# A change to a kernel

A Trainium2 kernel in raw Bass. Each change is traced through the code before it is run; then its result is given, and at the end why.

## The inputs

From the reference program:

~~~python
D_MODEL = 1024
BATCH = 1
SEQ = 256
DEPTH = 2
HEAD_DIM = 64
MIX_WIDTH = D_MODEL
MOBA_HEADS = 6
MLSTM_HEADS = 4
SWA_Q_HEADS = 6
SWA_KV_HEADS = 2
MOBA_WIDTH = MOBA_HEADS * HEAD_DIM
MLSTM_WIDTH = MLSTM_HEADS * HEAD_DIM
SWA_Q_WIDTH = SWA_Q_HEADS * HEAD_DIM
SWA_KV_WIDTH = SWA_KV_HEADS * HEAD_DIM
MOBA_BLOCK = 256
MOBA_TOPK = 3
MOBA_Q_CHUNK = 64
MLSTM_CHUNK = 64
CONV_WIDTH = 4
SWA_WINDOW = 128
ROPE_THETA = 10000.0
D_FF = 4 * D_MODEL
NORM_EPS = 1e-6
IN_SPLITS = (MOBA_WIDTH, MOBA_WIDTH, MOBA_WIDTH, SWA_Q_WIDTH, SWA_KV_WIDTH, SWA_KV_WIDTH, 2 * MLSTM_WIDTH, MLSTM_WIDTH, MLSTM_WIDTH, MLSTM_HEADS, MLSTM_HEADS)
IN_WIDTH = sum(IN_SPLITS)
GRID_W = 64
CTX_LEN = 256
N_Q_HEADS = 8
N_KV_HEADS = 2
GQA_GROUP = N_Q_HEADS // N_KV_HEADS
ATTN_WIDTH = N_Q_HEADS * HEAD_DIM
KV_WIDTH = N_KV_HEADS * HEAD_DIM
CONV_GROUPS = 4
CONV_WIDTH_2 = CONV_GROUPS * 64
CONV_K = 3
FOURIER_GROUPS = 4
FOURIER_GROUP_DIM = 64
N_BRANCHES = 3
D_FF_2 = 4 * D_MODEL
Q_BLOCK = 128
def setup_inputs(seed=0):
    out = dict(first_inputs(seed))
    for name, value in second_inputs(seed + 1).items():
        if name != "x":
            out[name + "_2"] = value
    return out
def setup_inputs(seed=0):
    import zlib
    import numpy as np
    out = dict(_drawn_inputs(seed))
    spreads = {}
    factors = {'conv_b': 4.109,
     'igate_b': 41.654,
     'mlstm_norm': 4.577,
     'moba_q_norm': 8.0,
     'moba_k_norm': 8.0,
     'swa_q_norm': 8.0,
     'swa_k_norm': 8.0,
     'swa_sinks': 3.645,
     'ctx_2': 8.0,
     'c_ctx_2': 3.045,
     'b_mod_2': 4.688,
     'g_norm1_2': 4.441,
     'g_norm2_2': 3.526,
     'g_q_2': 8.0,
     'g_k_2': 8.0}
    for name, (base, spread) in spreads.items():
        noise = np.random.default_rng([zlib.crc32(name.encode()), seed]).standard_normal(out[name].shape)
        drawn = base * np.exp(spread * noise) if base else spread * noise
        out[name] = __import__('jax').numpy.asarray(drawn.astype(out[name].dtype))
    for name, factor in factors.items():
        out[name] = (out[name] * factor).astype(out[name].dtype)
    return out
~~~

## The kernel

This version passes the check below. Parts that the changes do not touch are left out, as marked.

~~~python
from contextlib import ExitStack
from itertools import islice
import numpy as np
import concourse.bass as bass
from concourse import mybir
F32 = mybir.dt.float32
F32R = mybir.dt.float32r
ALU = mybir.AluOpType
ACT = mybir.ActivationFunctionType
AX_X = mybir.AxisListType.X
P = 128
D = 1024
KT = D // P
S = 256
NT = S // P
DEPTH = 2
DH = 64
# ... lines 18 to 20 left out
MOBA_H, ML_H, SWA_H, SWA_KV = 6, 4, 6, 2
C_MQ, C_MV, C_SQ, C_SV = 0, 2 * MOBA_H * DH, 3 * MOBA_H * DH, 3 * MOBA_H * DH + (SWA_H + SWA_KV) * DH
# ... lines 23 to 51 left out
M_SH, M_SC, M_GT = (0, 24), (8, 32), (16, 40)
class Slot:
# ... lines 54 to 59 left out
        self.c, self.here, self.step, self.n = c, groups > 0, step, 2 * groups
# ... lines 61 to 65 left out
    def at(self, j):
# ... lines 67 to 74 left out
        self.m_in = Slot(c, 2 * (l > 0), around=l > 0)
# ... lines 76 to 85 left out
        self.p, self.layer, self.stream = p, (0, 0, 1)[p], (1, 0, 0)[p]
# ... lines 87 to 89 left out
        self.m_in = Slot(self.c, 2 * (p != 1), around=p == 0)
        self.mod_bank = 2 if mini else 0
# ... lines 92 to 100 left out
        self.src = SRC1 * DEPTH + p + mini
# ... lines 102 to 117 left out
C_AT = 6
PASSES = []
# ... lines 120 to 122 left out
NO_SLOT = Slot(0, 0)
# ... lines 124 to 128 left out
        self.q, self.stream = q, 1 if mini else q.stream
        self.src, self.t, self.norm, self.pow = ((q.src - 1, q.t - 4, q.norm - 1, q.pow - 2) if mini else
                                                 (q.src, q.t, q.norm, q.pow))
# ... lines 132 to 134 left out
NORM_STEPS = [STEPS1 * l for l in range(DEPTH)]
K_ID, K_ONE, K_TRI = 0, 128, 256
K_M = 384
# ... lines 138 to 142 left out
def shape_constants():
# ... lines 144 to 148 left out
    low = np.float32(-1e30)
# ... lines 150 to 160 left out
    for at, a in ((K_R1, ang), (K_R2, ang2)):
# ... lines 162 to 177 left out
def build(nc, a, out):
    with ExitStack() as ctx:
        at = [16512]
# ... lines 181 to 186 left out
        def sem(name):
            return ctx.enter_context(nc.semaphore(name))
# ... lines 189 to 192 left out
        X = sb("X", [P, NT, D])
        at_ah = at[0]
        AHL = sb("AHL", [P, KT, 2, S], F32R)
        AH, AL = AHL[:, :, 0, :], AHL[:, :, 1, :]
        at_yn = at[0]
        YN = sb("YN", [P, NT, D])
# ... lines 199 to 202 left out
        at[0] = at_z + 32768
# ... lines 204 to 207 left out
        CT = sb("CT", [P, K_W])
        PAR = sb("PAR", [P, 256])
        MOD = sb("MOD", [P, DEPTH, 48, 2])
# ... lines 211 to 249 left out
        PR0 = sb("PR0", [P, P], F32, at_z)
        PR1 = sb("PR1", [P, P], F32, at_z + 512)
        ROWS = sb("ROWS", [P, 512], F32, at_yn)
        ROWS4 = sb("ROWS4", [P, 512], F32, at_scratch + 2048)
        TMP = sb("TMP", [P, 2, 512], F32, at_pm)
# ... lines 255 to 268 left out
        TM = sb("TM", [P, 2, 512], F32, at_pt)
        DGB = sb("DGB", [P, 8, P], F32, at_z)
        at_end = at[0]
        at[0] = at_scratch
        CTX = sb("CTX", [P, NT, D])
# ... lines 274 to 284 left out
        at[0] = max(at_end, at[0])
        assert at[0] <= nc.sbuf_usable_end, at[0]
        IDM = CT[:, K_ID:K_ID + P]
        ONES = CT[:, K_ONE:K_ONE + P]
        TRI = CT[:, K_TRI:K_TRI + P]
        PS = ctx.enter_context(nc.psum_tensor("PS", [P, 8, 512], F32))
        s_cst = sem("constants_loaded")
# ... lines 292 to 299 left out
        s_gfree = sem("group_evacuated")
        s_ufree = sem("ubank_evacuated")
# ... lines 302 to 307 left out
        s_par = sem("params_transposed")
# ... lines 309 to 311 left out
        s_dv = sem("dve_chain")
# ... lines 313 to 327 left out
        s_src = sem("transpose_source")
        s_tp = sem("transposed")
        s_thi = sem("activation_high")
        s_tlo = sem("activation_low")
# ... lines 332 to 338 left out
        s_nb = sem("row_max")
        s_e = sem("exp_done")
        s_pt = sem("probs_transposed")
        s_pe = sem("probs_copied")
        s_o = sem("head_output")
        s_oe = sem("head_output_copied")
        s_ok = sem("first_heads_kept")
        s_oh = sem("head_output_high")
        s_ps = sem("probs_scaled")
        s_ht = sem("mlstm_h_turned")
        s_hth = sem("mlstm_h_high")
        s_htl = sem("mlstm_h_low")
        s_ske = sem("sink_in")
        s_sko = sem("sink_exp")
        s_cv = sem("conv_done")
        s_sg = sem("conv_sigmoid")
        s_lqk = sem("mlstm_qk")
        s_ga = sem("gate_abs")
        s_gl = sem("gate_log")
        s_lf = sem("log_forget")
        s_b = sem("cum_forget")
        s_dg = sem("diag_e")
        s_eb = sem("e_rows")
        s_me = sem("mlstm_exponent")
# ... lines 363 to 480 left out
            yield next(chunks)
            yield from mod_chunks(q.m_mlp)
            yield from chunks
        LP = PASSES[-1]
        NCH = LP.end
        def wide(i, j):
            return i > 0 or j > 1
        def copies(q, i, j):
            return 14 * q + 4 * i + j - 1
# ... lines 490 to 496 stand in the diff
            return norm_scale(e.q, 0, e.stream)
        def norm_scale(q, n, stream):
            return (lambda k: SCL[:, q.layer, n, k, stream:stream + 1],
                    lambda k: MOD[:, q.layer, M_SH[n] + k, stream:stream + 1])
        def pair_of(k):
            return 2 * (k - 11)
        def probs2(v, n):
            return (PMB if v // 2 % 2 else PM)[:, v % 2, 0:n]
# ... lines 505 to 508 left out
        def turned_heads(pair):
            out = PS[:, 2, S * (pair % 2):S * (pair % 2) + S]
            return out, out if pair else YN[:, 1, 640:896], AH[:, pair, :], AL[:, pair, :]
        block = ctx.enter_context(nc.Block())
        @block.sync
        def _(sp):
            for t in range(NT):
                sp.dma_start(X[:, t, :], a["x"][0, P * t:P * t + P, :]).then_inc(s_xin[t], 16)
            def const(dst, src):
                sp.dma_start(dst, src).then_inc(s_cst, 16)
            def small_parameters():
                const(PR0[64:72, :], a["c_2"].rearrange("l (k p) -> (l k) p", p=P))
                const(PR0[72:80, :], a["c_ctx_2"].rearrange("(k p) -> k p", p=P))
                const(PR0[80:112, :], a["conv_w"].rearrange("l j (k p) -> (l j k) p", p=P))
# ... lines 523 to 527 left out
            def load(c, src, kt, n):
# ... lines 529 to 531 left out
                sp.dma_start(dst, src).then_inc(s_raw[c % RAW_N], 16)
            n_row = [0]
            def rows(dst, src):
                sp.dma_start(dst, src.partition_broadcast(P)).then_inc(s_row, 16)
# ... lines 536 to 544 left out
            for l in range(DEPTH):
                for k, (src, kt, n) in enumerate(chunks1(l)):
# ... lines 547 to 553 left out
                    if c == LAYERS[-1].c_mlp:
                        sp.wait_ge(s_src, SRC1 * l + 3)
# ... lines 556 to 563 left out
        def _(pool):
# ... lines 565 to 579 left out
            pool.wait_ge(s_src, SRC1 * DEPTH - 1)
# ... lines 581 to 591 left out
        def _(act):
# ... lines 593 to 595 left out
            def link(ins):
                chain[0] += 1
                ins.then_inc(s_av, 1)
                act.wait_ge(s_av, chain[0])
            def const(dst, src):
                act.dma_start(dst, src).then_inc(s_cst, 16)
# ... lines 602 to 604 left out
            def parameters():
                act.wait_ge(s_par, 1)
# ... lines 607 to 621 left out
            def sum_squares(src, free=None, m=NO_SLOT, junk=YN, tiles=range(NT)):
                for half in range(2):
                    if half:
                        spare(m, 0)
                    if free:
                        act.wait_ge(s_gfree, free - 1 + half)
                    cols = slice(512 * half, 512 * half + 512)
                    for t in tiles:
                        out = YN[:, t, cols] if junk is YN else junk[:, 2 * (NT * half + t):2 * (NT * half + t) + 2, :]
                        last = nc.scalar.activation(out, src[:, t, cols], ACT.Square, scale=D ** -0.5,
                                                    accum_out=SSQ[:, half, t:t + 1])
                last.then_inc(s_ss, 1)
            def high(n, scale=None, shift=None, steps=range(4)):
                for s in steps:
                    act.wait_ge(s_tp, n + s - steps[0] + 1)
                    dst = AH[:, 2 * s:2 * s + 2, :]
                    if scale is None:
# ... lines 639 to 644 stand in the diff
                                                    PS[:, norm_bank(n, s), 256 * j:256 * j + 256], ACT.Identity,
                                                    scale=scale(2 * s + j),
                                                    bias=0.0 if shift is None else shift(2 * s + j))
                    if whole:
                        last.then_inc(s_thi, 1)
                    else:
                        link(last)
                        cast(dst, out).then_inc(s_thi, 1)
            def copy_group(pair, c, dst, n):
# ... lines 654 to 657 left out
            def spare(m, j):
                if m.here:
                    ahead(m.c + j)
            def rows_out(m, bank, chunks=True):
                if m.here:
                    if m.around is None:
                        act.wait_ge(s_used, m.at(m.n - 1) + 1 + HL_N)
                    else:
                        act.wait_ge(s_mset, m.around + 1)
                    cast(ROWS[:, :], PS[:, bank, :]).then_inc(s_mrow, 1)
# ... lines 668 to 670 left out
            def mlp(q, c, u, late=NO_SLOT):
                e = EARLY.get(q)
                for i in range(4):
                    for j in range(8):
# ... lines 675 to 691 left out
                        if j < 4:
                            if wide(i, j):
                                act.wait_ge(s_ufree, u + 4 * i + j + 1 + 2)
# ... lines 695 to 704 left out
            for l in range(DEPTH):
                L = LAYERS[l]
                c0, g0, u0, t0, h0 = L.c_in, GR1 * l, UC1 * l, STEPS1 * l, 12 * l
# ... lines 708 to 716 left out
                else:
                    act.wait_ge(s_gfree, g0 + 1)
# ... lines 719 to 724 left out
                    act.wait_ge(s_gfree, g0 + 2)
# ... lines 726 to 737 left out
                for k in range(8):
# ... lines 739 to 742 left out
                    if k in (1, 2):
# ... lines 744 to 752 left out
                        last.then_inc(s_ufree, 1)
                    if k == 4:
                        copy_group(1, c0 + k, Z[:, :, 0:512], 512)
                        act.wait_ge(s_gfree, g0 + 4)
                        nc.scalar.activation(QK[:, :, 0:8, :].rearrange("p t h d -> p t (h d)"),
                                             Z[:, :, 0:512], ACT.Square).then_inc(s_sqa, 1)
                    if k == 5:
                        copy_group(0, c0 + k, Z[:, :, 512:768], 256)
                        act.wait_ge(s_gfree, g0 + 5)
                        nc.scalar.activation(QK[:, :, 8:12, :].rearrange("p t h d -> p t (h d)"),
                                             Z[:, :, 512:768], ACT.Square).then_inc(s_sq, 1)
                    if k == 6:
                        act.wait_ge(s_gfree, g0 + 3)
# ... lines 766 to 769 left out
                        nc.scalar.activation(GT2[:, :, :], GT2[:, :, :], ACT.Exp, scale=-1.0).then_inc(s_exm, 1)
# ... lines 771 to 799 left out
                def mlstm_high():
                    act.wait_ge(s_ht, l + 1)
                    cast(AH[:, 3, :], PS[:, 5, 0:S]).then_inc(s_hth, 1)
                def heads_out(pair):
                    act.wait_ge(s_o, 6 * l + pair + 1 + 1)
                    col = 2 * DH * pair if pair < MOBA_H // 2 else 2 * DH * pair + DH * ML_H
# ... lines 806 to 809 left out
                def rows_kept():
                    act.wait_ge(s_used, L.m_o.at(L.m_o.n - 1) + 1 + HL_N)
# ... lines 812 to 820 left out
                act.wait_ge(s_gfree, g0 + 7)
# ... lines 822 to 829 left out
                act.wait_ge(s_gfree, g0 + 8)
# ... lines 831 to 865 left out
            def keys_out(qk, j, ctx, bank):
                act.wait_ge(s_qt2, j + 1)
                cast(KTB[:, :, S * ctx:S * ctx + S],
                     PS[:, bank, :].rearrange("p (a n) -> p a n", a=2)).then_inc(s_qc2, 1)
            def gate_diagonals(q, n, dg):
                act.wait_ge(s_modc, 12 * q.layer + 6 * n + 6)
                for k in range(8):
                    last = nc.scalar.activation(dg[:, k, :], IDM, ACT.Identity,
                                                scale=MOD[:, q.layer, M_GT[n] + k, q.stream:q.stream + 1])
                last.then_inc(s_dgb, 1)
            def gate_rows(n, banks, factor):
                act.wait_ge(s_gt, n + 1)
                for j in range(2):
                    last = nc.scalar.activation(GTB[:, 512 * j:512 * j + 512], PS[:, banks[j], :], ACT.Identity,
                                                scale=factor)
# ... lines 881 to 886 left out
            def normed_high(q, t, scale, shift):
# ... lines 888 to 892 left out
                for b in range(2):
                    if b:
                        act.wait_ge(s_tv, 3 * q.p + 1)
                    cast(AH[:, 4 * b:4 * b + 4, 128 * t:128 * t + 128],
                         TMP[:, b, :].rearrange("p (a n) -> p a n", a=4)).then_inc(s_th, 1)
            def last_high(q, scale, shift):
                for g in range(4):
# ... lines 900 to 908 left out
                    cast(AH[:, 2 * g:2 * g + 2, 128:256], part).then_inc(s_th, 1)
# ... lines 910 to 916 left out
            for q in PASSES:
                c0, g0, R = q.c_in, q.g, CTX if q.stream else X
                n = 256 if q.stream else 512
                def pair(v0):
# ... lines 921 to 927 left out
                    for v in (v0, v0 + 1):
                        h, t = head_tile(v)
                        act.wait_ge(s_r2, q.att + v + 1)
                        nc.scalar.activation(probs2(v, n), probs2(v, n), ACT.Identity,
                                             scale=RN2[:, h, t:t + 1]).then_inc(s_e2, 1)
# ... lines 933 to 961 left out
                for k in range(19):
# ... lines 963 to 965 left out
                    if k == 18:
# ... lines 967 to 970 left out
                        cast(AH[:, 2:4, :], YF[:, :, :]).then_inc(s_yh, 1)
                    if k == 0 and not q.mini:
                        act.wait_ge(s_gfree, q.g + 2)
                    if k < 3:
                        act.wait_ge(s_used, q.ck(k) + 1 + HL_N)
                        cast(UB[:, k, :, :].rearrange("p a n -> p (a n)"), PS[:, 4 + (q.u + k) % 2, :]).then_inc(s_ufree, 1)
# ... lines 977 to 982 left out
                    if k == 6:
                        copy_group(0, q.ck(k), ZN[:, :, N_K:1024], 256)
                        act.wait_ge(s_gfree, g0 + 3 + 2)
# ... lines 986 to 1021 left out
                cast(AH[:, 4:8, :], YT[:, :, :]).then_inc(s_ath, 1)
# ... lines 1023 to 1041 left out
            for half in range(2):
# ... lines 1043 to 1046 left out
                act.wait_ge(s_gfree, LP.g + GR2 - 1 + half + 2)
# ... lines 1048 to 1053 left out
        def _(dve):
            chain = [0]
            def link(ins):
                chain[0] += 1
                ins.then_inc(s_dv, 1)
                dve.wait_ge(s_dv, chain[0])
# ... lines 1060 to 1063 left out
            def split(c):
                dve.wait_ge(s_hi, NTH[c] + 1)
                n = chunk_words(c)
                tt(LO[:, c % RAW_N, 0:n], RAW[:, c % RAW_N, 0:n], HI[:, NTH[c] % HL_N, 0:n].bitcast(F32),
                   ALU.subtract).then_inc(s_lo, 1)
# ... lines 1069 to 1071 left out
            def norm(n, m, src):
# ... lines 1073 to 1075 left out
                for t in range(NT):
                    last = ts(YN[:, t, :], src[:, t, :], RS[:, t:t + 1], None, ALU.mult)
                last.then_inc(s_src, 1)
            def low(n, scale=None, shift=None, steps=range(4)):
                first = n - steps[0] if n - steps[0] in NORM_STEPS else n
                for s in steps:
                    d, bank = 2 * s, norm_bank(first, s)
                    hi = AH[:, d:d + 2, :].bitcast(F32)
                    lo = AL[:, d:d + 2, :]
                    dve.wait_ge(s_thi, n + s - steps[0] + 1)
                    full = PS[:, bank, :] if scale is None else TMP[:, s % 2, :]
                    full = full.rearrange("p (a n) -> p a n", a=2)
                    if scale is not None and shift is not None and vector_scales(s, shift):
                        for j in range(2):
                            last = ts(TMP[:, s % 2, 256 * j:256 * j + 256], PS[:, bank, 256 * j:256 * j + 256],
                                      scale(d + j), shift(d + j), ALU.mult, ALU.add)
                        link(last)
                    if scale is not None and shift is None:
                        for j in range(2):
                            last = stt(lo[:, j, :], PS[:, bank, 256 * j:256 * j + 256], scale(d + j), hi[:, j, :],
                                       ALU.mult, ALU.subtract)
# ... lines 1097 to 1102 stand in the diff
                dve.wait_ge(s_rs, m + 1)
                tt(VAR[:, :], RS[:, 0:NT], RS[:, 0:NT], ALU.mult).then_inc(s_src, 1)
            def add_last(c, q, res=X, gate=None, g=None, var=None, norm_next=False):
                cols = slice(512, 1024)
                for t in range(NT):
                    if t:
                        dve.wait_ge(s_used, c + 1 + HL_N)
                    else:
                        dve.wait_ge(s_lx, q + 1)
                    src = PS[:, 2 + t, :]
                    if gate is not None:
                        if t == 0:
                            dve.wait_ge(s_gfree, g + 2)
                        link(tt(TM[:, t, :], src, gate[:, cols], ALU.mult))
                        src = TM[:, t, :]
                    if var is None:
                        last = tt(res[:, t, cols], src, res[:, t, cols], ALU.add)
                    else:
                        last = stt(res[:, t, cols], src, var[:, t:t + 1], res[:, t, cols], ALU.mult, ALU.add)
# ... lines 1122 to 1125 left out
            def add_group(c, half, res=X, gate=None, g=None, var=None):
                dve.wait_ge(s_used, c + 1 + HL_N)
                cols = slice(512 * half, 512 * half + 512)
                src = [PS[:, 2 * half + t, :] for t in range(NT)]
                if gate is not None:
# ... lines 1131 to 1134 left out
                    src = [TM[:, t, :] for t in range(NT)]
# ... lines 1136 to 1166 left out
            def mlp(q, c, u, m, later=None):
                e = EARLY.get(q)
                for i in range(4):
                    for j in range(8):
                        if j < 4 and wide(i, j):
# ... lines 1172 to 1174 left out
                            tt(up, up, PS[:, b:b + 2, 256:512], ALU.add).then_inc(s_ufree, 1)
# ... lines 1176 to 1186 left out
                        if j < 4:
# ... lines 1188 to 1192 left out
                            else:
                                stt(U2[:, j % 2, :], PS[:, 4 + (u + j) % 2, :], 0.0, RL[:, j % 2, :], ALU.max,
                                    ALU.mult).then_inc(s_ufree, 1)
                                dve.wait_ge(s_ufree, u + 4 * i + j + 1 + 2)
                            dve.wait_ge(s_hh, 16 * q + 4 * i + j + 1)
                            tt(HIDL[:, j // 2, cols:cols + 2, :].rearrange("p a n -> p (a n)"),
                               U2[:, j % 2, :], hid.bitcast(F32), ALU.subtract).then_inc(s_hl, 1)
# ... lines 1200 to 1207 left out
            for t, (rstd, normed) in enumerate(((s_rsf, s_srcf), (s_rs, s_src))):
                dve.wait_ge(rstd, 1)
                ts(YN[:, t, :], X[:, t, :], RS[:, t:t + 1], None, ALU.mult).then_inc(normed, 1)
            dve.wait_ge(s_hif, 1)
            tt(LO[:, 0, 0:4 * LOG], RAW[:, 0, 0:4 * LOG], HI[:, 0, 0:4 * LOG].bitcast(F32), ALU.subtract).then_inc(s_lof, 1)
            dve.wait_ge(s_hi, 1)
            tt(LO[:, 0, 4 * LOG:SW], RAW[:, 0, 4 * LOG:SW], HI[:, 0, 4 * LOG:SW].bitcast(F32),
               ALU.subtract).then_inc(s_lo, 1)
# ... lines 1216 to 1218 left out
            for l in range(DEPTH):
                L = LAYERS[l]
                c0, g0, u0, t0, h0 = L.c_in, GR1 * l, UC1 * l, STEPS1 * l, 12 * l
                if l:
                    dve.wait_ge(s_rsf, l + 1)
                    ts(YN[:, 0, :], X[:, 0, :], RS[:, 0:1], None, ALU.mult).then_inc(s_srcf, 1)
# ... lines 1225 to 1227 left out
                    ts(YN[:, 1, :], X[:, 1, :], RS[:, 1:2], None, ALU.mult).then_inc(s_src, 1)
# ... lines 1229 to 1285 left out
                def gates():
                    dve.wait_ge(s_gfree, g0 + 3)
# ... lines 1288 to 1290 left out
                    stt(GT2[:, :, :], f, 0.0, GT1[:, :, :], ALU.min, ALU.subtract).then_inc(s_lf, 1)
# ... lines 1292 to 1335 left out
                dve.wait_ge(s_ufree, u0 + 2 + 2)
# ... lines 1337 to 1348 left out
                def weigh():
                    dve.wait_ge(s_mex, l + 1)
                    dve.wait_ge(s_ms3, l + 1)
                    for j in range(3):
                        for b in range(2):
                            m = ME[:, j, b:ML_H:2, :]
                            col = 256 * (j % 2)
# ... lines 1356 to 1366 left out
                def heads_low(pair):
                    dve.wait_ge(s_oh, 3 * l + pair + 1)
                    _, out, hi, lo = turned_heads(pair)
                    tt(lo, out, hi.bitcast(F32), ALU.subtract).then_inc(s_oe, 1)
                def invert(h1, n):
                    link(nc.vector.reciprocal(RIN[:, h1:h1 + n, :], SUM[:, h1:h1 + n, :]))
                def divide(h1, n):
                    col = DH * h1 if h1 < MOBA_H else DH * (h1 + ML_H)
# ... lines 1375 to 1443 left out
                tt(YN[:, :, MOBA_H * DH:(MOBA_H + ML_H) * DH], HM[:, :, :],
                   MN[:, l:l + 1, :].to_broadcast((P, NT, ML_H * DH)), ALU.mult).then_inc(s_src, 1)
# ... lines 1446 to 1456 left out
                divide(10, 2).then_inc(s_src, 1)
                split(L.c_o + 1)
                dve.wait_ge(s_hth, l + 1)
                tt(AL[:, 3, :], PS[:, 5, 0:S], AH[:, 3, :].bitcast(F32), ALU.subtract).then_inc(s_htl, 1)
# ... lines 1461 to 1522 left out
            def merged_low(q, t):
                for b in range(2):
                    part = slice(4 * b, 4 * b + 4), slice(128 * t, 128 * t + 128)
                    dve.wait_ge(s_th, q.tile(0, t, b) + 1)
                    tt(AL[:, part[0], part[1]], PS[:, 6 + b, :].rearrange("p (a n) -> p a n", a=4),
                       AH[:, part[0], part[1]].bitcast(F32), ALU.subtract).then_inc(s_tl, 1)
            def normed_low(q, t, scale, shift):
# ... lines 1530 to 1534 left out
                for b in range(2):
                    part = slice(4 * b, 4 * b + 4), slice(128 * t, 128 * t + 128)
                    dve.wait_ge(s_th, q.tile(1, t, b) + 1)
                    tt(AL[:, part[0], part[1]], TMP[:, b, :].rearrange("p (a n) -> p a n", a=4),
                       AH[:, part[0], part[1]].bitcast(F32), ALU.subtract).then_inc(s_tl, 1)
            def last_low(q, scale, shift):
                def part(g):
                    return TMP[:, g // 2, 256 * (g % 2):256 * (g % 2) + 256].rearrange("p (a n) -> p a n", a=2)
                for h in range(2):
# ... lines 1544 to 1549 left out
                    for b in (2 * h, 2 * h + 1):
                        dve.wait_ge(s_th, q.tile(1, 1, b) + 1)
                        tt(AL[:, 2 * b:2 * b + 2, 128:256], part(b), AH[:, 2 * b:2 * b + 2, 128:256].bitcast(F32),
                           ALU.subtract).then_inc(s_tl, 1)
            def tile_norm(q, t, R):
# ... lines 1555 to 1557 left out
                ts(YN[:, t, :], R[:, t, :], RS[:, t:t + 1], None, ALU.mult).then_inc(s_nt, 1)
            for q in PASSES:
                c0, g0, R = q.c_in, q.g, CTX if q.stream else X
                n = 256 if q.stream else 512
# ... lines 1562 to 1569 left out
                        dve.wait_ge(s_x2, q.att + v + 1 + 2)
                        nc.vector.reciprocal(RN2[:, h, t:t + 1], SM2[:, h, t:t + 1]).then_inc(s_r2, 1)
                        if v >= 2:
                            turned_out(v - 2)
                def turned_out(v):
                    dve.wait_ge(s_t2, q.att + v + 1 + 2)
                    dve.wait_ge(s_o2, 8 * q.p + v // 2 + 1)
                    nc.vector.tensor_copy(PTS[:, v % 2, 0:n], PS[:, 6 + v % 2, 0:n]).then_inc(s_p2, 1)
                if q.mini:
# ... lines 1579 to 1585 stand in the diff
                    head_norm(q, q.pow, 8, True)
                else:
                    spare(q.m_in, 0, 1, 2, 3)
                for k in range(19):
                    ahead(q.ck(k))
                    if k == MOD_K + q.m_o.n:
                        mod_out(q.m_o, 3)
                    if k == 0:
                        mod_out(q.m_in, q.mod_bank)
                        if q.mini:
                            norm_scales(1, 1)
                    if k == 18:
                        dve.wait_ge(s_yh, q.p + 1)
                        tt(AL[:, 0:2, :], YC[:, :, :], AH[:, 0:2, :].bitcast(F32), ALU.subtract)
                        tt(AL[:, 2:4, :], YF[:, :, :], AH[:, 2:4, :].bitcast(F32), ALU.subtract).then_inc(s_yl, 1)
                    if k == 3:
                        dve.wait_ge(s_ufree, q.u + 3 + 2)
# ... lines 1603 to 1607 left out
                    if k in (4, 5):
# ... lines 1609 to 1612 left out
                        if k == 5:
                            tt(YC[:, :, :], YC[:, :, :], UB[:, 0, :, :], ALU.mult).then_inc(s_yc, 1)
                            dve.wait_ge(s_gfree, g0 + 1 + 2)
# ... lines 1616 to 1644 left out
                tt(AL[:, 4:8, :], YT[:, :, :], AH[:, 4:8, :].bitcast(F32), ALU.subtract).then_inc(s_atl, 1)
# ... lines 1646 to 1663 left out
                normed_low(q, 0, *norm_scale(q, 1, q.stream))
                output_step(q, 1, 1, R)
                tile_norm(q, 1, R)
                last_low(q, *norm_scale(q, 1, q.stream))
                split(q.c_mlp + 1 + q.m_mlp.n)
                split(q.c_mlp + 2 + q.m_mlp.n)
                mlp(q.mlp, q.c_mlp, q.u + 3, q.m_mlp)
                dve.wait_ge(s_gtc, 2 * q.p + 2)
                add_group(q.c_mlp + 30 + q.m_mlp.n, 0, R, GTB, g0 + 9)
                add_last(q.c_mlp + 31 + q.m_mlp.n, q.mlp, R, GTB, g0 + 10)
        @block.tensor
        def _(pe):
            mm = nc.tensor.matmul
            def idle_products(bank, *columns, at=K_M):
# ... lines 1678 to 1702 stand in the diff
                        for t in range(NT):
                            col = 128 * (2 * (s + first) + k)
                            last = nc.tensor.transpose(PS[:, norm_bank(n, s + first), 256 * k + 128 * t:256 * k + 128 * t + 128],
                                                       src[:, t, col:col + 128], IDM)
                    last.then_inc(s_tp, 1)
                return n
            def tile_by_tile(l, n, m, bank):
                if m.here:
                    for j in range(3):
                        mod_chunk(m, j, bank)
                for t in range(NT):
                    if t:
                        pe.wait_ge(s_src, SRC1 * l + 1)
                    else:
                        pe.wait_ge(s_srcf, l + 1)
                    for s in range(4):
                        for k in range(2):
                            col = 256 * s + 128 * k
                            last = nc.tensor.transpose(PS[:, norm_bank(n, s), 256 * k + 128 * t:256 * k + 128 * t + 128],
                                                       YN[:, t, col:col + 128], IDM)
                        if t:
                            last.then_inc(s_tp, 1)
# ... lines 1725 to 1731 stand in the diff
                    pe.wait_ge(s_tlo, n + s + 1)
                    for k in range(2):
                        for t in range(NT):
                            col = 128 * (2 * s + k)
                            last = nc.tensor.transpose(PS[:, 6 + s % 2, 256 * k + 128 * t:256 * k + 128 * t + 128],
                                                       X[:, t, col:col + 128], IDM)
                    last.then_inc(s_tp, 1)
            def tile_split(n, j):
                if n is not None and j % 2 == 0:
                    pe.wait_ge(s_tlo, n + j // 2 + 1 + 2)
# ... lines 1742 to 1747 left out
            def tokens_out(c, bank, kt, n, ah, al, first, last, ts=None, tile=0, tiles=range(NT), half=False, apart=False, uses=1):
# ... lines 1749 to 1751 left out
                for t in tiles:
                    o = PS[:, bank + t, 0:n]
# ... lines 1754 to 1776 left out
            def first_features(c, u, ts, free):
                for j in range(2):
                    pe.wait_ge(s_ufree, u + j + 1)
# ... lines 1780 to 1828 left out
            def mod_chunk(m, j, bank, signal=True):
                c, at = m.at(j), C_AT - 2 * (j // 2)
                pe.wait_ge(s_raw[c % RAW_N], 16 * (c // RAW_N + 1))
                for k in range(4):
                    last = mm(PS[32 * k:32 * k + 32, bank, :], C32[:, 4 * (j % 2) + k, at:at + 32],
                              RAW[:, c % RAW_N, 512 * k:512 * k + 512], start=j == 0, stop=j == m.n - 1)
                if signal and (m.around is None or j < 2):
                    last.then_inc(s_used, 1)
                if m.around is not None and j == m.n - 1:
                    last.then_inc(s_mset, 1)
# ... lines 1839 to 1849 left out
            def mlp(q, c, u, m, ts, free=None, tiles=None):
# ... lines 1851 to 1853 left out
                for i in range(4):
                    for j in range(2 if free and i == 0 else 0, 4):
                        pe.wait_ge(s_ufree, u + 4 * i + j + 1)
                        first = i == 0 and j == 0
# ... lines 1858 to 1868 left out
                    for j in range(4):
# ... lines 1870 to 1873 left out
                        if e and i == 3 and j == 0:
                            pe.wait_ge(s_ufree, u + 4 * i + 2 + 1 + 2)
                        if e and i == 3 and j < 3:
                            transposes(e.src, e.t + j + (j > 0), YN, ((0, 1), (2,), (3,))[j], first=j + (j > 0))
            for l in range(DEPTH):
                L = LAYERS[l]
                c0, g0, u0, t0, h0 = L.c_in, GR1 * l, UC1 * l, STEPS1 * l, 12 * l
                pe.wait_ge(s_ufree, u0 + 2)
                pe.wait_ge(s_gfree, g0 + 1)
                tile_by_tile(l, t0, L.m_in, 0)
                pe.wait_ge(s_gfree, g0 + 2)
# ... lines 1885 to 1887 left out
                for j in range(2):
                    pe.wait_ge(s_ufree, u0 + j + 1)
# ... lines 1890 to 1943 left out
                def values(pair):
# ... lines 1945 to 1948 left out
                    if pair < MOBA_H // 2:
                        pe.wait_ge(s_pe, h0 + 2 * pair + 2 + 2)
                        out = turned_heads(pair)[0]
                        for t in range(NT):
                            for h in (2 * pair, 2 * pair + 1):
                                col = C_MV + DH * h
# ... lines 1955 to 1959 left out
                    for h in (2 * pair, 2 * pair + 1):
                        col = C_MV + DH * h if h < MOBA_H else C_SV + DH * ((h - 6) // 3)
# ... lines 1962 to 1979 left out
                def turn_mlstm():
                    pe.wait_ge(s_src, SRC1 * l + 2)
# ... lines 1982 to 1988 left out
                pe.wait_ge(s_gfree, g0 + 3)
# ... lines 1990 to 1992 left out
                pe.wait_ge(s_gfree, g0 + 4)
                half_group(c0 + 6, 1, 0)
                half_group(c0 + 7, 1, 1)
                pe.wait_ge(s_gfree, g0 + 5)
                half_tile(c0 + 8, 0, 0, 0)
                pe.wait_ge(s_lqk, l + 1)
                pe.wait_ge(s_ufree, u0 + 2 + 2)
                for j, (t, s) in enumerate(((0, 0), (1, 0), (1, 1))):
                    for h in range(ML_H):
                        r = 64 * (h % 2)
                        col = 256 * (j % 2) + 128 * (h // 2)
# ... lines 2004 to 2008 left out
                pe.wait_ge(s_gfree, g0 + 6)
# ... lines 2010 to 2023 left out
                pe.wait_ge(s_gfree, g0 + 7)
# ... lines 2025 to 2037 left out
                pe.wait_ge(s_gfree, g0 + 8)
# ... lines 2039 to 2079 left out
                pe.wait_ge(s_tlo, ts + 1 + 2)
                out_part(L.c_o + 1, (0, 1), rows=4)
                pe.wait_ge(s_tlo, ts + 2 + 2)
# ... lines 2083 to 2089 left out
            def turn_heads(n, steps):
                for j, (h, bank) in enumerate(steps):
                    pe.wait_ge(s_qc2, n + (2 if len(steps) == 1 else j + 1 if j < 2 else 2))
# ... lines 2093 to 2160 left out
            for q in PASSES:
                c0, g0 = q.c_in, q.g
                qt0 = 3 * q.p + (1 if q.mini else 0)
                n = 256 if q.stream else 512
                def scores2(v0):
                    for v in (v0, v0 + 1):
                        pe.wait_ge(s_x2, q.att + v + 1)
                    for v in (v0, v0 + 1):
                        h, t = head_tile(v)
                        r = 64 * (h % 2)
                        mm(PS[:, 4 + v % 2, 0:n], QT2[r:r + 64, h // 2, 128 * t:128 * t + 128],
                           KTB[r:r + 64, 0 if h // 4 == h % 2 else 1, 2 * S - n if q.stream else 0:2 * S],
                           start=True, stop=True).then_inc(s_s2, 1)
                def turn2(v0):
                    for v in (v0, v0 + 1):
                        pe.wait_ge(s_e2, q.att + v + 1)
                        pe.wait_ge(s_p2, q.att + v + 1)
                        for j in range(n // 128):
                            last = nc.tensor.transpose(PS[:, 6 + v % 2, 128 * j:128 * j + 128],
                                                       probs2(v, n)[:, 128 * j:128 * j + 128], IDM)
                        last.then_inc(s_t2, 1)
                def values2(v0):
                    m, t = divmod(v0 // 2, 2)
                    pe.wait_ge(s_p2, q.att + v0 + 2 + 2)
                    pe.wait_ge(s_oe2, 4 * q.p + m + 1)
                    for j in range(n // 128):
                        for e in range(2):
                            last = mm(PS[DH * e:DH * e + DH, 2, 128 * t:128 * t + 128],
                                      VB[:, j + 2 * q.stream, DH * (m // 2):DH * (m // 2) + DH],
                                      PTS[:, e, 128 * j:128 * j + 128], start=j == 0, stop=j == n // 128 - 1)
                    last.then_inc(s_o2, 1)
                if q.mini:
                    pe.wait_ge(s_gfree, g0 - 1 + 1)
# ... lines 2194 to 2200 stand in the diff
                        mod_chunk(q.m_in, j, q.mod_bank)
                for k in range(3):
                    pe.wait_ge(s_ufree, q.u + k + 1)
                    features_out(c0 + k if k else q.m_in.first_weights(), 4 + (q.u + k) % 2, AH, AL, None if k else ts,
                                 uses=1 if k else q.m_in.uses())
                    if k == 1 and q.mini:
                        pe.wait_ge(s_qw2, q.qk)
                        turn_heads(qt0 - 1, ((8, 6),))
                    if k == 0:
                        mod_columns(q.m_in, q.mod_bank)
                if not q.mini:
                    mod_done(q.m_in)
                pe.wait_ge(s_gfree, g0 + 1)
                tokens_out(c0 + 3, 0, KT, 256, AH, AL, True, True)
                pe.wait_ge(s_gfree, g0 + 2)
                if q.mini:
                    mod_done(q.m_in)
                for h in range(2):
                    half_group(c0 + 4 + h, 1, h)
                pe.wait_ge(s_gfree, g0 + 3)
                tokens_out(c0 + 6, 0, KT, 256, AH, AL, True, True)
# ... lines 2222 to 2229 left out
                for k in range(7, 19):
                    if k % 2:
                        pe.wait_ge(s_gfree, g0 + GATE_EVACS[(k - 7) // 2] + 2)
# ... lines 2233 to 2242 left out
                    if k == 10:
                        pe.wait_ge(s_qw2, q.qk + 1)
                        pe.wait_ge(s_fyc, q.p + 1)
                        pe.wait_ge(s_ufree, q.u + 3 + 2)
# ... lines 2247 to 2254 left out
                    if MOD_K <= k < MOD_K + q.m_o.n:
                        j = k - MOD_K
                        if j == 0:
                            pe.wait_ge(s_gfree, g0 + 5 + 2)
# ... lines 2259 to 2305 left out
N_CONST, N_ROWS = 10, 9
# ... lines 2307 to 2325 left out
~~~

## The check

Each version is built for the chip and then run in the instruction-level simulator with its race detector on. The run must end, and the outputs must be finite and agree with the reference within bounds. A version can fail by a data race, a semaphore race, a deadlock, NaN or inf, wrong values, a read of memory that it has not written, or a refusal by the build. The simulator fills memory that was never written with NaN and refuses most reads of bytes that still belong to an earlier tile.

## Change 1, to the kernel above

~~~diff
--- before.py
+++ after.py
@@ -490,7 +490,7 @@
         def wide_banks(j):
             return 4 if j % 2 else 6
         def norm_bank(n, s):
-            return 4 + s if n in NORM_STEPS else 6 + s % 2
+            return 4 + s if n in NORM_STEPS or n == LP.t else 6 + s % 2
         def vector_scales(s, shift):
             return shift is None or s % 2 == 1
         def scaled_by(e):
@@ -639,6 +639,8 @@
                         cast(dst, PS[:, norm_bank(n, s), :].rearrange("p (a n) -> p a n", a=2)).then_inc(s_thi, 1)
                         continue
                     whole = vector_scales(s, shift)
+                    if not whole and s == 2 and n == LP.t:
+                        act.wait_ge(s_tlo, n + 1 + 2)
                     out = dst if whole else TMP[:, s % 2, :].rearrange("p (a n) -> p a n", a=2)
                     for j in range(2):
                         last = nc.scalar.activation(out[:, j, :],
@@ -1097,6 +1099,23 @@
                         last.then_inc(s_tlo, 1)
                     else:
                         tt(lo, full, hi, ALU.subtract).then_inc(s_tlo, 1)
+            def shifted_low(n, scale, shift):
+                def moved(s):
+                    dve.wait_ge(s_tp, n + s + 1)
+                    for j in range(2):
+                        last = ts(TMP[:, 1, 256 * j:256 * j + 256], PS[:, norm_bank(n, s), 256 * j:256 * j + 256],
+                                  scale(2 * s + j), shift(2 * s + j), ALU.mult, ALU.add)
+                    link(last)
+                def rest(s):
+                    dve.wait_ge(s_thi, n + s + 1)
+                    tt(AL[:, 2 * s:2 * s + 2, :], TMP[:, s % 2, :].rearrange("p (a n) -> p a n", a=2),
+                       AH[:, 2 * s:2 * s + 2, :].bitcast(F32), ALU.subtract).then_inc(s_tlo, 1)
+                moved(1)
+                rest(0)
+                rest(1)
+                moved(3)
+                rest(2)
+                rest(3)
             def inverse_variance(n, m):
                 dve.wait_ge(s_ss, n + 1)
                 stt(MS[:, 0:2], SSQ[:, 0, :], EPS, SSQ[:, 1, :], ALU.add, ALU.add).then_inc(s_ms, 1)
@@ -1579,7 +1598,7 @@
                     ahead(q.c - 1)
                     norm(q.norm, q.pow - 1, R)
                     spare(q.m_in, 0, 1)
-                    low(q.t, *norm_scale(q, 0, q.stream))
+                    shifted_low(q.t, *norm_scale(q, 0, q.stream))
                     spare(q.m_in, 2)
                     head_squares(q, q.qk - 1, 8)
                     spare(q.m_in, 3)
@@ -1678,25 +1697,14 @@
                 for n in columns:
                     mm(PS[:, bank, 0:n], ONES, CT[:, at:at + n], start=True, stop=True)
             pe.wait_ge(s_ct, 16)
-            idle_products(3, 384, 384, 384, at=0)
-            pe.wait_ge(s_cst, 16 * N_CONST)
-            nc.tensor.transpose(PS[:, 2, 0:120], PR0[0:120, :], IDM[0:120, 0:120])
-            nc.tensor.transpose(PS[:, 2, 128:236], PR1[0:108, :], IDM[0:108, 0:108]).then_inc(s_par, 1)
-            idle_products(3, 384, at=0)
-            def transposes(source, n, src, steps=range(4), m=NO_SLOT, bank=2, first=0, free=0, idle=()):
-                if m.here:
-                    if free:
-                        pe.wait_ge(s_gfree, free)
-                    for j in range(3):
-                        mod_chunk(m, j, bank)
-                if idle:
-                    idle_products(*idle[0])
+            idle_products(3, 384, 384, at=0)
+            def turn_parameters():
+                pe.wait_ge(s_cst, 16 * N_CONST)
+                nc.tensor.transpose(PS[:, 2, 0:120], PR0[0:120, :], IDM[0:120, 0:120])
+                nc.tensor.transpose(PS[:, 2, 128:236], PR1[0:108, :], IDM[0:108, 0:108]).then_inc(s_par, 1)
+            def transposes(source, n, src, steps=range(4), first=0):
                 pe.wait_ge(s_src, source + 1)
                 for s in range(len(steps)):
-                    if m.here and s == 2:
-                        mod_chunk(m, 3, bank)
-                        if idle:
-                            idle_products(*idle[1])
                     if n:
                         pe.wait_ge(s_tlo, n + s + 1)
                     for k in range(2):
@@ -1725,7 +1733,24 @@
                 if m.here:
                     mod_chunk(m, 3, bank)
                 else:
-                    idle_products(3, 384, 384, at=0)
+                    turn_parameters()
+                    idle_products(3, 384, 384, 384, at=0)
+            def four_banks(q):
+                pe.wait_ge(s_gfree, q.g + 1)
+                for j in range(3):
+                    mod_chunk(q.m_in, j, q.mod_bank)
+                idle_products(3, 128)
+                pe.wait_ge(s_ufree, q.u + 2)
+                pe.wait_ge(s_tlo, q.t + 2)
+                pe.wait_ge(s_src, q.src + 1)
+                for s in range(4):
+                    for k in range(2):
+                        for t in range(NT):
+                            col = 128 * (2 * s + k)
+                            last = nc.tensor.transpose(PS[:, norm_bank(q.t, s), 256 * k + 128 * t:256 * k + 128 * t + 128],
+                                                       YN[:, t, col:col + 128], IDM)
+                    last.then_inc(s_tp, 1)
+                mod_chunk(q.m_in, 3, q.mod_bank)
             def residual_turned(free, n, steps):
                 pe.wait_ge(s_gfree, free)
                 for s in steps:
@@ -2194,7 +2219,7 @@
                     tokens_out(q.c - 1, 0, KT, 256, AH, AL, True, True, q.t - 4)
                 ts = q.t
                 if q.mini:
-                    transposes(q.src, q.t, YN, m=q.m_in, bank=q.mod_bank, free=g0 + 1, idle=((5, 128), (5, 512, 256)))
+                    four_banks(q)
                 elif q.m_in.here:
                     for j in range(q.m_in.n):
                         pe.wait_ge(s_gfree, g0 + 1)
~~~

### Trace

**Step 1. Hunks in order.**
- `norm_bank`: step s of `n == LP.t` moves from banks 6/7 to bank 4+s.
- `high`: at s=2 of `LP.t`, a new ACT wait `s_tlo >= n+3`.
- New `shifted_low` on DVE: reads PS, TMP, AH; writes TMP[:,1] and AL; increments `s_tlo` four times.
- The mini pass calls it in place of `low`.
- PE start: the parameter transposes (bank 2, `s_cst`, `s_par`) become `turn_parameters`; `transposes` loses its slot and idle arguments.
- `tile_by_tile`: the branch without a slot calls `turn_parameters` and then idles in bank 3.
- New `four_banks` replaces the mini call of `transposes`.

**Step 2. Who gets the new banks?** `LP = PASSES[-1]`. Early transposes use n = e.t, e.t+2, e.t+3, and for the mini pass e.t = q.t-4. These reach q.t-1 at most, so they never equal `LP.t` and keep banks 6/7. In the mini pass PE, ACT and `shifted_low` all pass q.t, so all three map s=0..3 to banks 4,5,6,7.

**Step 3. Are banks 4 to 7 free before `four_banks` writes?** `s_ufree` carries an offset of 2: slot k waits for `q.u + k + 1`, and a completed slot is awaited as index+1+2. `pe.wait_ge(s_ufree, q.u + 2)` therefore covers every use before q.u, the wide mlp banks included. `pe.wait_ge(s_tlo, q.t + 2)` covers every low step before q.t, so earlier transposes in 6/7 are drained. Idle products go to bank 3. The group at g0-1 uses bank 0 (`tokens_out(q.c - 1, 0, ...)`), so g0-2 held banks 2/3, and `s_gfree >= q.g + 1` is that group's release under the same offset. Bank 2 for `mod_chunk` has the same cover.

**Step 4. Can the next matmuls overwrite a bank still being read?** `features_out` for k=0 writes bank 4+q.u%2, while `tile_split` at j=0 waits only `s_tlo >= n+3`, the end of `rest(0)`. If q.u is even, the target is bank 4; its only reader, ACT s=0, is finished before `rest(0)`. If odd, it is bank 5, which ACT s=1 may still be reading.

The printed uses are three feature slots plus sixteen mlp slots per pass (`q.u + 3`, `u + 4*i + j`). From `UC1 * DEPTH` with DEPTH=2, the third pass starts at an even number plus 38, an even q.u. The definition of q.u is left out, but the printed uses give bank 4. k=1 uses bank 5 after k=0 has passed all four low waits. `turn_heads(((8, 6),))` writes bank 6 after those too.

**Step 5. TMP reuse.** ACT writes TMP[:,0] at s=0 and s=2. Formerly PE's wait on `s_tlo` per step delayed s=2; that wait is gone. The replacement `s_tlo >= n+3` is met by `rest(0)`, the reader of TMP[:,0]. At s=0, `s_tp >= n+1` follows PE's wait for all older lows.

On DVE, `moved(1)` writes TMP[:,1] and links; `rest(1)` reads it; `moved(3)` overwrites it after the read on the same in-order queue, then links. `rest(3)` reads only after the link. AL and AH reads follow `s_thi >= n+s+1`. The increments go 0,1,2,3, as `tile_split` expects.

**Step 6. Is there a cycle?** PE issues four transposes without waiting on this pass's lows. ACT s=0 and s=1 need only `s_tp`; `moved(1)` needs `s_tp >= n+2`; `rest(0)` needs ACT s=0; ACT s=2 needs `rest(0)`; `rest(2)` needs ACT s=2. The chain is acyclic. `mod_chunk` 3 now follows the transposes but still precedes `features_out`, so the order of `s_used` stays, and its `s_raw` wait is for a load.

**Step 7. Do ACT and DVE meet in a bank?** `moved(1)` waits only for `s_tp >= n+2`, and ACT's s=1 activation reads the same bank 5 after the same count. Nothing orders the two reads; the same holds for s=3 in bank 7. Both only read and PE's write is ordered before both, so the values have no hazard of bytes. But the Trainium skill's PSUM page says that a ScalarE read and a VectorE read of one bank and quadrant at once raise a collision. On silicon that is a fault.

Whether the check's detector counts two reads is not printed. One indirect sign: `s_tv` is counted `3 * q.p`, one for `normed_high`, leaving two for `last_high`/`last_low`, one per half bank pair. That suggests that passing code already has DVE and ACT sharing a bank's columns there, but those lines are left out. This remains the open risk.

**Step 8. Late parameters.** For l=0 the slot has no groups, so `tile_by_tile` runs `turn_parameters` after both tiles' transposes. Those need IDM (covered by `s_ct`) and `s_srcf`/`s_src`, which DVE raises after `s_rsf` and `s_rs`. If ACT called `parameters()` before forming these, PE and ACT would wait on each other; likewise if the initial `s_gfree` or `s_ufree` came from it. ACT's call site and those first increments are left out. Nothing printed ties the norm to PAR. Bank 2 is written before the first half group there by the same queue, while `parameters()` reads it on ACT. PE's next wait is `s_gfree >= g0+2`; no printed line ties that read to it, before the change or after. PR0/PR1 lie in Z, which `copy_group` writes only after later PE products.

**Step 9. Operands and arguments.** `ts` with two [P,1] scalars from SCL and MOD has the same form as in `low`. The `rest` subtraction has one F32 and one bitcast F32R SBUF input, as before. The remaining printed call of `transposes` passes steps and `first` only. `moved` reads MOD and SCL earlier than before.

**Step 10. Weighing.** Slot, bank and TMP orders close by count. The riskiest new access is the read of bank 5 in `moved(1)`: its data is closed by `dve.wait_ge(s_tp, n + s + 1)`, while its overlap with ACT's read is not closed. A read against a read changes no value, so the forecast is a pass, with a bank conflict as the first alternative and a start-up deadlock behind it.

Verdict before the run: it passes the check (chance of passing: 64 in 100).

### Result

The version failed with a data race.

~~~text
PsumBankConflict: PSUM bank conflict (core 0): Activation READ(PS) and the earlier DVE READ(PS) both use PSUM bank 5, partitions 0-31, and nothing orders them: the earlier instruction is DVE instruction #1126 and engine Activation is only synchronized with DVE instructions through #1123.
Prior Instruction I-5465 : DVE TensorScalarPtr out=[dt.float32@TMP_104_set+768:[[1024, 128], [1, 256]]] in=[dt.float32@PS_set+2816:[[4096, 128], [1, 256]], dt.float32@SCL_88_set+38:[[64, 128], [1, 1]], dt.float32@MOD_62_set+102:[[192, 128], [1, 1]]] op0=AluOpType.mult reverse0=False op1=AluOpType.add reverse1=False apply_transpose=False is_tensor_scalar_addr=False is_scalar_tensor_tensor=False is_tensor_tensor_scan=False negate_second_output=False  update:S[dve_chain]++1
Current Instruction I-2785 : ACT Activation wait:S[transposed]>=34 out=[dt.float32r@AHL_53_set+1024:[[4096, 128], [1, 256]]] in=[dt.float32@PS_set+2560:[[4096, 128], [1, 256]], dt.float32@MOD_62_set+100:[[192, 128], [1, 1]], dt.float32@SCL_88_set+36:[[64, 128], [1, 1]], 0] func=ActivationFunctionType.Identity 
~~~

## Trying a fix

Step 7 found this: DVE #1126 is the second `ts` of `moved(1)` at PS+2816, and Activation's s=1 read starts at PS+2560, both in bank 5. `moved` must wait on `s_thi`, not `s_tp`; that also orders the pair in bank 7.

~~~diff
--- before.py
+++ after.py
@@ -1102,5 +1102,5 @@
             def shifted_low(n, scale, shift):
                 def moved(s):
-                    dve.wait_ge(s_tp, n + s + 1)
+                    dve.wait_ge(s_thi, n + s + 1)
                     for j in range(2):
                         last = ts(TMP[:, 1, 256 * j:256 * j + 256], PS[:, norm_bank(n, s), 256 * j:256 * j + 256],
~~~

`s_thi >= n+s+1` follows ACT's read of the same bank, and ACT itself waited for `s_tp`. No cycle arises: ACT s=1 precedes its new `s_tlo` wait, and `rest(0)`, which frees ACT s=2, precedes `moved(3)`. Since `moved(1)` still precedes `rest(0)`, bank 5 is drained before `features_out` starts. What stays open is any fault this conflict hid. Chance of passing: 82 in 100.

The patched version failed with a data race.

~~~text
RaceCondition: Single-core race (core 0)
WRITE(TMP_104) without proper synchronization with prior op READ(TMP_104) which is DVE instruction #1128, but this WRITE is only synchronized with DVE instructions through #1127.
Prior Instruction I-5470 : DVE TensorTensor wait:S[activation_high]>=34 out=[dt.float32r@AHL_53_set+1280:[[4096, 128], [512, 2], [1, 256]]] in=[dt.float32@TMP_104_set+512:[[1024, 128], [1, 512]], dt.float32@AHL_53_set+1024:[[4096, 128], [512, 2], [1, 256]]] op=AluOpType.subtract  update:S[activation_low]++1
[cut]
~~~

### A second try, on top of the first

The bank conflict is gone, and a fault it hid shows. DVE #1128, reading TMP+512, is `rest(1)`; #1127 is `rest(0)`. The message is cut before the current instruction, but here the only writer of TMP[:,1] after `rest(1)` is the `ts` of `moved(3)`. Its wait `s_thi >= n+4` reaches ACT s=3, behind ACT s=2 with `s_tlo >= n+3`, hence `rest(0)` only. Step 5 took the in-order queue as enough. In `low`, PE's wait `s_tlo >= n+4` before the s=3 transposes passed the end of the s=1 subtraction on; `four_banks` dropped it. `moved(3)` must wait for `rest(1)`, whose count is n+1+1+2 = n+4. The general form `n + s + 1` in `moved` gives that. ACT's reuse of TMP[:,0] is already closed by `rest(0)`, which waits for the cast.

~~~diff
--- before.py
+++ after.py
@@ -1102,4 +1102,5 @@
             def shifted_low(n, scale, shift):
                 def moved(s):
+                    dve.wait_ge(s_tlo, n + s + 1)
                     dve.wait_ge(s_thi, n + s + 1)
                     for j in range(2):
~~~

`moved(3)` now waits for `s_tlo >= n+4`, the completion of `rest(1)`, issued before it on the same queue, so it cannot block. For `moved(1)` the count n+2 is that of all older low steps, which PE already awaited in `four_banks`. No semaphore gains an increment. The remaining risk is a later race that relied on another dropped wait. Chance of passing: 84 in 100.

The patched version passed the check.

The pass confirms both waits together: `s_thi` keeps the two engines' reads in banks 5 and 7 apart, and `s_tlo` orders `moved(3)` after `rest(1)`; the patched version was not run on a chip. The patch cures the faults. It gives up the vector shift beside or ahead of ACT's activation, but keeps the four banks. "`moved` must wait on `s_thi`" is too strong: ACT waiting for DVE's read would also order them.

## Why change 1 failed

The deciding rule is on the Trainium skill's PSUM page: two engines may not use one bank and quadrant at once, two reads included. Before the change, the `s_thi` wait in `low` stood before the vector read and kept it behind ACT's activation.

The second fault has its own rule, shown by the second message: for the check, a DVE write over bytes that an earlier DVE instruction reads needs a wait that covers that instruction's completion, or an explicit drain, and the order of issue does not count as such.

A chip would be harmed whenever the bank reads overlap: that page measured ScalarE-read against VectorE-read raising the error on 20/20 executes, and says that colliding readers mostly get wrong data.

The trace in hindsight. Step 7 found the pair, the bank and the missing order, and named s=3 as well. It kept this as the open risk, yet said "the values have no hazard of bytes", and Step 10 let the fault go with "A read against a read changes no value". Both statements are false on a chip: the PSUM page says that colliding readers mostly get wrong data, and its collisions include disjoint columns.

Step 7 also leaned on the `s_tv` count as a sign that passing code shares banks; a count shows no unordered pair.

Step 5 closed the overwrite of `TMP[:, 1]` on "the same in-order queue". The second run showed that this is not enough for the check. The step had noticed that PE's wait per step was gone and that a new ACT wait replaced its effect for `TMP[:, 0]`, but did not ask the same of `TMP[:, 1]` on DVE. For that reason Step 10's "Slot, bank and TMP orders close by count" is false too: no count closed this overwrite. The patched version supplies that order with the `s_tlo` wait.

To carry over. When a change starts one engine's use of a PSUM bank on an earlier signal, as `moved` did with the transpose's count, check that its accesses and those of every other engine to that bank and quadrant are still ordered, even if both only read or touch disjoint columns. When it also drops a wait on another engine, list each buffer reuse that the wait ordered, those within one engine's queue included.
